# A change to a kernel

A Trainium2 kernel in raw Bass. Each change is traced through the code before it is run; then its result is given, and at the end why.

## The inputs

From the reference program:

~~~python
D_MODEL = 1024
BATCH = 1
SEQ = 512
DEPTH = 2
CHUNK = 64
Q_BLOCK = 128
HEAD_DIM = 64
N_HEADS_TOTAL = D_MODEL // HEAD_DIM
N_HEADS_B = N_HEADS_TOTAL // 4
N_HEADS_A = (N_HEADS_TOTAL - N_HEADS_B) // 2
N_HEADS_C = N_HEADS_TOTAL - N_HEADS_A - N_HEADS_B
DIFF_QK_DIM = HEAD_DIM // 2
DIFF_V_DIM = HEAD_DIM
WIDTH_A = N_HEADS_A * HEAD_DIM
WIDTH_B = N_HEADS_B * DIFF_V_DIM
WIDTH_C = N_HEADS_C * HEAD_DIM
B_QK_WIDTH = N_HEADS_B * 2 * DIFF_QK_DIM
D_MIX = WIDTH_A + WIDTH_B + WIDTH_C
IN_COLS = 3 * WIDTH_A + 2 * B_QK_WIDTH + WIDTH_B + 3 * WIDTH_C
LEFT_CHUNKS = 8
BAND = (LEFT_CHUNKS + 1) * CHUNK
REL_CLIP = 128
D_FF = 2816
NORM_EPS = 1e-6
NEG_INF = -1e30
FFN_RESIDUAL_WEIGHT = 0.5
N_META = 16
GROUP_HEAD_DIM = 64
D_MIX_2 = D_MODEL
ATTN_HEADS = 8
ATTN_HEAD_DIM = 64
D_ATTN = ATTN_HEADS * ATTN_HEAD_DIM
D_CONV = D_MIX_2 // 4
D_SC = D_MIX_2 - D_ATTN - D_CONV
CONV_KERNEL = 31
SC_KERNEL = 3
FFN_KERNEL = 3
RMS_EPS = 1e-6
LN_EPS = 1e-5
D_IN = sum(IN_SPLITS)
def setup_inputs(seed=0):
    out = dict(first_inputs(seed))
    for name, value in second_inputs(seed + 1).items():
        if name != "x":
            out[name + "_2"] = value
    return out
def setup_inputs(seed=0):
    import zlib
    import numpy as np
    out = dict(_drawn_inputs(seed))
    spreads = {}
    factors = {'diff_lambda_q1': 2.984,
     'diff_lambda_k1': 7.104,
     'a_dw_b_2': 4.28,
     'a_ln_g_2': 2.871,
     'a_ln_b_2': 8.0}
    for name, (base, spread) in spreads.items():
        noise = np.random.default_rng([zlib.crc32(name.encode()), seed]).standard_normal(out[name].shape)
        drawn = base * np.exp(spread * noise) if base else spread * noise
        out[name] = __import__('jax').numpy.asarray(drawn.astype(out[name].dtype))
    for name, factor in factors.items():
        out[name] = (out[name] * factor).astype(out[name].dtype)
    return out
~~~

## The kernel

This version passes the check below. Parts that the changes do not touch are left out, as marked.

~~~python
import math
from contextlib import ExitStack
import concourse.bass as bass
from concourse import mybir
F32 = mybir.dt.float32
F32R = mybir.dt.float32r
ALU = mybir.AluOpType
ACT = mybir.ActivationFunctionType
AX = mybir.AxisListType
P = 128
D = 1024
KD = D // P
FF = 2816
KF = FF // P
SEQ = 512
META = 16
LEAD = 4
LAYERS = 2
PAIR = 2 * P
QTM = (SEQ + META) // 2
# ... lines 21 to 25 left out
FFN_GRAN = UP_GRAN + DOWN_GRAN
# ... lines 27 to 57 left out
SPLIT2_DVE = 25
MIX2_GRAN = OUT2 + OUT_GRAN
TAPS = 31
QB = 5
# ... lines 62 to 66 left out
PAR_DWB, PAR_LNG, PAR_LNB, PAR_SUBLN, PAR_SCW = 176, 180, 184, 188, 190
# ... lines 68 to 76 left out
        self.tiles, self.tr = [], []
# ... lines 78 to 86 left out
        self.conv = conv
class Ffn:
    def __init__(self, gb, gb2, ev, hb, gate, up, upoff, down):
        self.gb, self.gb2, self.ev, self.hb = gb, gb2, ev, hb
# ... lines 91 to 95 left out
def schedule1():
    n = UNITS1
    steps = [Step() for s in range(n + LAG1 + 1)]
    for s, st in enumerate(steps):
        st.pv = []
# ... lines 101 to 107 left out
            st.pv = [s - LAG1 - 1]
            if st.pv[0] % 4 == 3:
                st.pairs = [st.pv[0] // 4]
# ... lines 111 to 122 stand in the diff
    return steps
def t_events1(steps):
    order = []
    for st in steps:
# ... lines 127 to 132 left out
    return {e: n for n, e in enumerate(order)}
# ... lines 134 to 150 left out
def schedule2():
    steps = [Step() for s in range(UNITS2 + 3)]
    items = [("h", g, hf, t) for g in range(8, PW2) for hf in range(2) for t in range(8)]
    for s, st in enumerate(steps):
        st.sc = s if s < UNITS2 else None
        st.tr = s - 2 if 2 <= s < UNITS2 + 2 else None
        st.pv = s - 3 if s >= 3 else None
        st.vt = s // QB if s % QB == 1 and s < UNITS2 else None
        st.sums = SUMS_STEP.get(s, (None, None, None))
        k = FILL2[s] if s < len(FILL2) else 0
        tiles, items = items[:k], items[k:]
        a, c = (k + 2) // 3, k - k // 3
        st.parts = [tiles[:a], tiles[a:c], tiles[c:]]
        st.pw = False
    assert not items
    steps[18].parts = [[("w", 0, 0), ("w", 0, 1)], [], [("w", 1, 0), ("w", 1, 1)]]
    steps[18].pw = True
    last = [("h", PW2 + 1, hf, t) for hf in range(2) for t in range(8)]
    steps[19].parts = [last[:6], last[6:11], last[11:]]
    steps[20].parts = [[], [("o", 0, 0)], [("o", 1, 0)]]
    steps[21].parts = [[], [("o", 0, 1), ("o", 1, 1)], [("o", 0, 6), ("o", 1, 6)]]
    steps[22].parts = [[("o", 0, 2), ("o", 1, 2)], [("o", 0, 4), ("o", 1, 4)], [("o", 0, 5), ("o", 1, 5)]]
    for st in steps:
        parts = [i for part in st.parts for i in part]
        st.halves = [(i[1], i[2]) for i in parts if i[0] == "h" and i[3] == 7]
        st.done = [g for g, hf in st.halves if hf == 1] + ([PW2] if ("w", 1, 1) in parts else [])
# ... lines 177 to 179 left out
    for st in steps:
# ... lines 181 to 188 left out
    return sum(k is not None for st in STEPS2[:step] for k in st.sums)
KIND = ["F1", "M1", "F1"] * LAYERS + ["M2", "F2"] * LAYERS
LAYER = [g // 3 for g in range(3 * LAYERS)] + [g // 2 for g in range(2 * LAYERS)]
# ... lines 192 to 194 left out
IN = [[(0, SEQ // 2), (SEQ // 2, SEQ // 2)] if k[1] == "1" else [(0, QTM), (QTM, QTM)] for k in KIND[:-1]]
# ... lines 196 to 207 left out
def pre(g, h):
    return 4 * g + h + 1
# ... lines 210 to 221 left out
def program(nc, I, out):
    with ExitStack() as ctx:
        def sb(name, shape, dt=F32):
# ... lines 225 to 227 left out
        TM = SEQ + META
        x = sb("x", [P, KD, TM])
        y = sb("y", [P, KD, TM])
        xhi, xlo = sb("xhi", [P, KD, TM], F32R), sb("xlo", [P, KD, TM], F32R)
        raw = [sb(f"raw{i}", [P, 1024]) for i in range(2)]
        whi = [sb(f"whi{i}", [P, 1024], F32R) for i in range(3)]
        wlo = [sb(f"wlo{i}", [P, 1024], F32R) for i in range(3)]
        SS = sb("S", [P, 6, TM + META])
        S = [SS[:, i, :] for i in range(6)]
# ... lines 237 to 239 left out
        ones = sb("ones", [P, SEQ])
        eps = sb("eps", [P, 1])
# ... lines 242 to 254 left out
        ps = ctx.enter_context(nc.psum_tensor("ps", [P, 8, 512], F32))
# ... lines 256 to 268 left out
        def ab(name, shape, dt=F32):
# ... lines 270 to 369 left out
            s.norm_sums = sem("norm_sums")
            s.norm_log = sem("norm_log")
# ... lines 372 to 431 left out
        CR = 2
        b1 = Stack(
            n=1, s=first_semaphores("b1",
                                    semaphores("b1")), T=SEQ, off=META, nh=1, TW=P, NT=4, GL=2 * FFN_GRAN + MIX1_GRAN,
            evf_layer=4 * UP_ITERS, conv=False)
        b2 = Stack(
            n=2, s=second_semaphores("b2", semaphores("b2")), T=TM, off=0, nh=2, TW=88, NT=6, GL=FFN_GRAN + MIX2_GRAN,
            evf_layer=2 * UP_ITERS, conv=True)
        last = Stack(
            n=2, s=b2.s, T=LEAD + SEQ, off=META - LEAD, nh=2, TW=b2.TW, NT=b2.NT, GL=b2.GL, evf_layer=b2.evf_layer,
            conv=True)
        def stack2(l):
            return last if l == LAYERS - 1 else b2
        def halves(b):
            return [(h * b.w, b.w) for h in range(b.nh)]
# ... lines 447 to 452 left out
        def load_raw(sp, b, g, slot, src, shape):
            sp.wait_ge(b.s.weights_split, g + 1)
            k, c = shape
            dst = raw[slot][:, 0:k * c].rearrange("p (k c) -> p k c", k=k)
            sp.dma_start(dst, src.rearrange("(k p) c -> p k c", p=P)).then_inc(b.s.weights_landed[slot], 16)
        def split_hi(act, b, g, g2, slot, n=1024, into=None):
            act.wait_ge(b.s.weights_landed[slot], 16 * g2 + 16)
            if into is None:
                act.wait_ge(b.s.granules_done, g + 1)
                into = whi[slot]
            act.activation(into[:, 0:n], raw[slot][:, 0:n], ACT.Copy).then_inc(b.s.weights_hi, 1)
        def split_lo(eng, b, g, slot, n=1024, handover=False, hi=None, lo=None):
            if handover:
                eng.wait_ge(b.s.weights_split, g + CR)
            eng.wait_ge(b.s.weights_hi, g + 1)
            hi, lo = (whi[slot], wlo[slot]) if hi is None else (hi, lo)
            eng.tensor_tensor(lo[:, 0:n], raw[slot][:, 0:n], hi[:, 0:n].bitcast(F32),
                              ALU.subtract).then_inc(b.s.weights_split, 1)
# ... lines 471 to 479 left out
        def home(g, m, q):
# ... lines 481 to 484 left out
            if m not in LATE[g] or (KIND[g][0] == "F" and q < 2):
                return whi[q % 2], wlo[q % 2]
            if KIND[g][0] == "F":
# ... lines 488 to 490 left out
            t = late1 if KIND[g] == "M1" else late2
            return t[:, 2 * j, :], t[:, 2 * j + 1, :]
        def obank(g, m, o):
            if KIND[g] == "M2":
                return 2 * (m % 2) + 4 * o
            return o if KIND[g] == "M1" and m == 0 else 4 * (m % 2) + 2 * o
        def sum_bank(g, what):
# ... lines 498 to 505 stand in the diff
        def xcols(g, h):
            t0, w = IN[g][h]
            return OFF[g] + t0, w
        def part_mm(pe, o, wh, wl, hi, lo, first, last):
            pe.matmul(o, wh, hi, start=first, stop=False)
            pe.matmul(o, wh, lo, start=False, stop=False)
            return pe.matmul(o, wl, hi, start=False, stop=last)
        def pe_post_sum(pe, g, h):
            t0, w = OUT[g][h]
            o = ps[:, sum_bank(g, "post 0") if h == 0 else sum_bank(g + 1, "post 1"), 0:w]
            if h == 0:
                pe.wait_ge(e.out_free, OUTS[g] + 3)
            pe.wait_ge(e.y_summed, ADDS[g + 1] - (2 if h == 0 and KIND[g][0] == "M" else 0))
            pe.matmul(o, ones[:, 0:P], acc[:, t0:t0 + w], start=True, stop=False)
            pe.wait_ge(e.y_squared, 8 * (g + 1) - (1 - h) * len(LATE[g]))
            pe.matmul(o, ones[:, 0:P], sq[0][:, t0:t0 + w], start=False, stop=False)
            pe.matmul(o, ones[:, 0:P], sq[1][:, t0:t0 + w], start=False, stop=True).then_inc(e.norm_sums, 1)
        def pe_pre_sum(pe, g, h):
            c0, w = xcols(g, h)
# ... lines 525 to 533 stand in the diff
            def tile(h, n, t):
                bank, wcol, c, start, stop = t
                t0, w = IN[g][h]
                ws = slice(wcol, wcol + P)
                return part_mm(pe, view(bank, h, not stop_any), whi[n][:, ws], wlo[n][:, ws], xhi[:, c, t0:t0 + w],
                               xlo[:, c, t0:t0 + w], start, stop)
            stop_any = any(t[4] for t in tiles[2])
            for h, (t0, w) in enumerate(IN[g]):
                pe.wait_ge(e.out_free, max(OUTS[g] - 1 + h, 0))
                for p in range(4):
                    now = [(n, t) for n in range(2) for t in tiles[n] if t[2] // 2 == p]
                    pe.wait_ge(e.x_hi, 8 * g + 4 * h + p + 1)
                    for n in range(2):
                        if h == 0 and any(n == i and t is tiles[n][0] for i, t in now):
                            pe.wait_ge(b.s.weights_split, gb + n + 1 + CR)
# ... lines 549 to 553 left out
                    for n, (bank, wcol, c, start, stop) in now:
                        ins = pe.matmul(view(bank, h), whi[n][:, wcol:wcol + P], xlo[:, c, t0:t0 + w],
                                        start=False, stop=stop)
                        if h == 1 and (bank, wcol, c, start, stop) == tiles[n][-1]:
                            ins.then_inc(b.s.granules_done, 1)
                    if h == 0 and p == 1 and g > 0:
                        pe_post_sum(pe, g - 1, 1)
                if h == 0:
                    pe.wait_ge(b.s.weights_split, gb + 2 + 1 + CR)
                    if g == 0:
                        pe.wait_ge(e.x_new, 7)
# ... lines 565 to 586 stand in the diff
            t0, w = OUT[g][h]
            act_norm(act, post(g, h), sum_bank(g, "post 0") if h == 0 else sum_bank(g + 1, "post 1"),
# ... lines 589 to 595 stand in the diff
            act.wait_ge(e.x_new, 8 * g + 4 * h + p + 1)
            for c in (2 * p, 2 * p + 1):
                ins = act.activation(xhi[:, c, t0:t0 + w], x[:, c, c0:c0 + w], ACT.Copy, scale=gain(col, LAYER[g], c))
            ins.then_inc(e.x_hi, 1)
        def act_x_square(act, g, h, p):
            c0, w = xcols(g, h)
            act.activation(y[:, 2 * p:2 * p + 2, c0:c0 + w], x[:, 2 * p:2 * p + 2, c0:c0 + w],
                           ACT.Square).then_inc(e.x_squared, 1)
        def dve_x_lo(dve, g, col, h, p):
            t0, w = IN[g][h]
            c0, _ = xcols(g, h)
# ... lines 607 to 613 left out
        def dve_x_sum(dve, g, h, ch):
            c0, w = xcols(g, h)
            dve.wait_ge(e.x_squared, 8 * g + 4 * h + 4)
            for n in (4, 2):
                a = y[:, 0:n, c0:c0 + w]
                ch(dve.tensor_tensor(a, a, y[:, n:2 * n, c0:c0 + w], ALU.add))
                ch.wait()
            dve.tensor_tensor(y[:, 0, c0:c0 + w], y[:, 0, c0:c0 + w], y[:, 1, c0:c0 + w],
                              ALU.add).then_inc(e.x_summed, 1)
        def pool_y(pool, b, g):
            def add(dst, src):
                pool.tensor_tensor(dst, dst, src, ALU.add).then_inc(e.y_summed, 1)
# ... lines 626 to 642 left out
        def act_yevac(act, b, g, m, post_col):
            for o in range(2):
# ... lines 645 to 647 left out
                dst = acc if c == 0 else sq[c % 2]
                act.activation(tview(b, dst[:, 0:b.T]), pview(b, obank(g, m, o)),
                               ACT.Square).then_inc(e.y_squared, 1)
            for o in range(2):
                c = 2 * m + o
                ins = act.activation(tview(b, y[:, c, OFF[g]:OFF[g] + b.T]), pview(b, obank(g, m, o)), ACT.Copy,
                                     scale=gain(post_col, LAYER[g], c))
            ins.then_inc(e.out_free, 1)
        def act_ypart(act, b, g, gb, nq, m, h, post_col):
# ... lines 657 to 660 left out
            else:
                act.wait_ge(b.s.granules_done, gb + nq * (m + 1) + CR)
# ... lines 663 to 670 left out
            for o in range(2):
                c = 2 * m + o
                ins = act.activation(y[:, c, y0:y0 + w], ps[:, b0 + o * step, 0:w], ACT.Copy,
                                     scale=gain(post_col, LAYER[g], c))
            ins.then_inc(e.out_free, 1)
        def dve_edge(dve, g, ch, factor, nxt, third=None):
            for h in range(2):
                t0, w = OUT[g][h]
                c0, _ = ycols(g, h)
# ... lines 680 to 688 left out
                for p in range(4):
                    x2 = x[:, 2 * p:2 * p + 2, c0:c0 + w]
# ... lines 691 to 695 left out
                        third()
                    if nxt is not None and p > 0:
                        dve_x_lo(dve, g + 1, nxt, h, p - 1)
# ... lines 699 to 706 stand in the diff
            for i, n_ in enumerate(P1):
                sp.dma_start(prow[0][16 * i:16 * i + 16, :], rows(n_)).then_inc(s_ld[0], 16)
            load_raw(sp, b, f.gb(0) + 1, 1, up_rows(0, 1), (4, PAIR))
# ... lines 710 to 712 left out
            for i, n_ in enumerate(["diff_lambda_q1", "diff_lambda_k1", "diff_lambda_q2", "diff_lambda_k2"]):
# ... lines 714 to 720 left out
        def sp_ffn(sp, b, l, f, first=False):
            def up_rows(i, q):
                W = f.gate if q < 2 else f.up
                return W[bass.ds(l * D + (q % 2) * 512, 512), bass.ds(i * PAIR + f.upoff * (q // 2), PAIR)]
# ... lines 725 to 729 left out
            if first:
                sp.wait_ge(s_revd, 16)
                b0 = rev_dram[0:1, P - 1:P]
                src = bass.AP(tensor=b0.tensor, offset=b0.offset, ap=[[640, 12], [-1, P], [1, SEQ]])
                sp.dma_start(tbias_dram, src).then_inc(s_tbias, 16)
            for m in range(DOWN_PAIRS):
# ... lines 736 to 742 stand in the diff
            if first:
# ... lines 744 to 749 stand in the diff
                    if apart:
                        for h, (t0, w) in enumerate(IN[0]):
                            ins = part_mm(pe, ps[:, bank + h, 0:w], whi[q % 2][:, wcol:wcol + P],
                                          wlo[q % 2][:, wcol:wcol + P], xhi[:, k, t0:t0 + w], xlo[:, k, t0:t0 + w],
                                          False, kk == 3)
                        continue
                    ins = tile_mm(pe, b, bank, q % 2, wcol,
                                  xhi[:, k, :], xlo[:, k, :], first and kk == 0, not first and kk == 3)
            ins.then_inc(b.s.granules_done, 1)
        def pe_out(pe, b, g, gb, qs, hi, lo, ready=None, second=None, begun=0):
            nq = len(qs)
            for m in range(begun, LATE[g][0]):
# ... lines 762 to 765 left out
                for q, kn in enumerate(qs):
                    pe.wait_ge(b.s.weights_split, gb + nq * m + q + 1 + CR)
# ... lines 768 to 774 left out
                    ins.then_inc(b.s.granules_done, 1)
            pe_late(pe, b, g, gb, [range(4 * q, 4 * q + kn) for q, kn in enumerate(qs)], hi, lo)
        def pe_late(pe, b, g, gb, qs, hi, lo):
            nq = len(qs)
            whole = 2 if KIND[g][0] == "F" else 0
            def tile(h, m, q, k, o):
                t0, w = OUT[g][h]
                wcol = (k % 4) * PAIR + o * P
                wh, wl = home(g, m, q)
                return part_mm(pe, ps[:, obank(g, m, o) + h, 0:w], wh[:, wcol:wcol + P], wl[:, wcol:wcol + P],
                               hi[:, k, t0:t0 + w], lo[:, k, t0:t0 + w], q == 0 and k == qs[0][0],
                               q == nq - 1 and k == qs[-1][-1])
            for q in range(whole):
# ... lines 788 to 790 left out
                pe.wait_ge(b.s.weights_split, gb + nq * m + q + 1 + CR)
# ... lines 792 to 795 left out
                ins.then_inc(b.s.granules_done, 1)
            for h in range(2):
                n = 0
                for m in LATE[g]:
                    if h == 0 and not whole:
                        pe.wait_ge(e.out_free, OUTS[g] + m - 1)
                    for q in range(whole, nq):
                        if h == 0:
                            pe.wait_ge(b.s.weights_split, gb + nq * m + q + 1 + CR)
# ... lines 805 to 810 left out
                        if h == 1:
                            ins.then_inc(b.s.granules_done, 1)
                    if h == 0:
                        ins.then_inc(e.part_done, 1)
        def pe_ffn(pe, b, g, f):
# ... lines 816 to 826 stand in the diff
            pe.wait_ge(b.s.hidden_free, f.ev(l) + 2 * UP_ITERS - 1 + CR)
            pe_out(pe, b, g, f.gb(l) + UP_GRAN, DOWN_Q, hhi, hlo,
                   lambda k: pe.wait_ge(b.s.hidden_lo, f.hb(l) + k + 1),
                   lambda: pe.wait_ge(b.s.hidden_free, f.ev(l) + 2 * UP_ITERS + CR))
        def act_ffn(act, b, g, f):
            l = LAYER[g]
# ... lines 833 to 835 left out
            def first_tap(i, up):
                for o in range(2):
                    act.wait_ge(b.s.up_in, 2 * f.hb(l) + 4 * i + 2 * up + o + 1)
                    act.activation(S[2 + 2 * up + o][:, 0:b.T], S[o][:, 2:2 + b.T], ACT.Copy,
                                   scale=tap(l, 2, 2 * i + o, up)).then_inc(b.s.last_tap, 1)
# ... lines 841 to 873 left out
        def out_hi(act, b, g, gb, gb2, qs, j):
# ... lines 875 to 881 left out
            if KIND[g][0] == "F":
                act.wait_ge(b.s.granules_done, gb + nq * late + {0: -1, 1: 0, 2: 1, 3: 1, 4: 2, 5: 2}[q] + CR)
            elif m == 1:
                act.wait_ge(b.s.granules_done, gb - (1 - q) + CR)
            elif m == late and q == 0:
                act.wait_ge(b.s.pv_done, (LAYER[g] + 1) * (UNITS1 if b.n == 1 else UNITS2))
            split_hi(act, b, gb + j, gb2 + j // 2, j % 2, n, into)
        def act_out(act, b, g, gb, gb2, qs, first=2):
# ... lines 890 to 894 left out
            def next_hi(j):
                if g + 1 < NSTAGES:
                    if j < 2:
                        act.wait_ge(b.s.granules_done, gb + nq * DOWN_PAIRS - 6 + j + 1 + CR)
                    first_hi(act, g + 1, j)
            for j in range(nq * late):
# ... lines 901 to 911 left out
                if j % nq == nq - 1:
                    act.wait_ge(b.s.granules_done, gb + j + 1 + CR)
# ... lines 914 to 947 left out
        def first_hi(act, g, j):
            b = b1 if KIND[g][1] == "1" else b2
            gb, gb2 = GB[KIND_AT[g]], GB2[KIND_AT[g]]
            split_hi(act, b, gb(LAYER[g]) + j, gb2(LAYER[g]) + j // 2, j % 2, into=whi[j])
# ... lines 952 to 962 stand in the diff
                                      ALU.mult).then_inc(b.s.up_in, 1)
                dve.wait_ge(b.s.up_in, 2 * f.hb(l) + 4 * i + 2 * up + 2)
                dve.sem_inc(b.s.hidden_free, 1)
# ... lines 966 to 979 left out
            def gate(i):
                dve.wait_ge(b.s.granules_done, gb + 4 * i + 2 + CR)
# ... lines 982 to 988 left out
            def up(i):
                dve.wait_ge(b.s.granules_done, gb + 4 * i + 4 + CR)
# ... lines 991 to 1004 left out
                lo_split(i + 1, 2)
# ... lines 1006 to 1009 left out
                for o in range(2):
                    dve.wait_ge(b.s.hidden_hi, f.hb(l) + 2 * i + o + 1)
                    h = bass.ds(2 * i + o, 1)
# ... lines 1013 to 1019 stand in the diff
                    ch(dve.memset(S[o][:, 0:2], 0.0))
            gate(0)
            lo_split(1, 0)
            lo_split(1, 1)
# ... lines 1024 to 1026 left out
            per = 6 if b.conv else 2
            with dve.Fori(1, UP_ITERS) as i:
                base, n0 = ch.base, ch.n
                ch.base = base + (i - 1) * per
                lo_split(i, 3)
# ... lines 1032 to 1038 left out
        def dve_out(dve, b, g, gb, qs, ch, first=2):
# ... lines 1040 to 1043 left out
            if KIND[g][1] == "1" and g + 1 < NSTAGES and KIND[g + 1][1] == "2":
                dve.wait_ge(b1.s.weights_split, LAYERS * b1.GL + CR)
                dve.sem_inc(b2.s.weights_split, CR)
# ... lines 1047 to 1054 left out
        def act_first(act):
# ... lines 1056 to 1064 left out
            act.sem_inc(b1.s.weights_landed[0], 16)
            act.activation(whi[2][:, :], raw2[:, :], ACT.Copy).then_inc(b1.s.weights_hi, 1)
# ... lines 1067 to 1083 left out
        mgb = lambda l: l * b1.GL + FFN_GRAN
# ... lines 1085 to 1087 left out
        def sp_mix1(sp, l):
            b = b1
            for p in range(8):
                for j in range(3):
                    g = 3 * p + j
                    src = win1[bass.ds(l * D, D), QKV1[p][j]:QKV1[p][j] + P]
                    load_raw(sp, b, mgb(l) + g, g % 2, src, (8, P))
                if p == 1:
                    sp.wait_ge(e.norm_sums, pre(3 * l + 1, 1))
# ... lines 1097 to 1102 left out
        def sp_wout(sp, b, l, gb, W):
            for m in range(DOWN_PAIRS):
                for q in range(2):
                    src = W[bass.ds(l * D + q * 512, 512), m * PAIR:(m + 1) * PAIR]
# ... lines 1107 to 1114 left out
        def pe_mix1(pe, l):
            b, s = b1, b1.s
            sub = l * 3 + 1
            U = l * UNITS1
            TE = l * len(TEV1)
            def gtile(g, t):
                if t == 0:
                    pe.wait_ge(s.weights_split, mgb(l) + g + 1 + CR)
# ... lines 1123 to 1125 left out
                if t == 7:
                    ins.then_inc(s.granules_done, 1)
            def otile(g, t):
                q = g - 24
                o, kk = (t // 4, t % 4) if q == 0 else (t % 2, t // 2)
                if t == 0:
                    pe.wait_ge(s.weights_split, mgb(l) + g + 1 + CR)
# ... lines 1133 to 1142 left out
                if t == 7:
                    ins.then_inc(s.granules_done, 1)
            def fill(tiles):
                for g, t in tiles:
                    (gtile if g < 24 else otile)(g, t)
# ... lines 1148 to 1194 left out
            def norm_sums(c):
# ... lines 1196 to 1200 left out
                pe_constants(pe)
            pe_first(pe, b, sub, mgb(l), [[(gbank1(g), t * P, t, t == 0, t == 7) for t in range(8)] for g in range(3)])
            for st in STEPS1:
# ... lines 1204 to 1211 stand in the diff
                    fill(st.parts[0])
                for u in st.pv:
                    pv(u)
                for u in st.tr:
                    ptrans(u, 1)
                if st.sc != 0:
                    fill(st.parts[1])
                if st.extra is not None:
                    norm_sums(0)
# ... lines 1221 to 1229 left out
        def act_mix1(act, l):
            b, s = b1, b1.s
            sub = l * 3 + 1
# ... lines 1233 to 1256 left out
            def exps(u):
# ... lines 1258 to 1267 left out
                for h in range(2):
                    act.wait_ge(s.max_done, l * MAX1 + 12 + 2 * (u - 12) + h + 1)
                    for m in range(2):
                        ins = act.activation(m1.w[u % 3][:, 2 * m + h, 0:n], ps[:, sbank(u, h, m), 0:n], ACT.Exp,
                                             bias=m1.nmax[u % 3][:, 2 * h + m:2 * h + m + 1],
# ... lines 1273 to 1276 left out
            def sigmoids(u):
# ... lines 1278 to 1283 left out
                act.activation(w[:, 2:4, 0:n], S_, ACT.Sigmoid, scale=-1.0).then_inc(s.exp_done, 1)
# ... lines 1285 to 1289 left out
            for n_step, st in enumerate(STEPS1):
# ... lines 1291 to 1313 left out
                if st.extra is not None:
                    for c in range(2):
                        act.wait_ge(s.transposed, TE + TEV1["x", c] + 1)
                        act.activation(m1.rb[:, c, :], ps[:, 2, :], ACT.Ln, bias=eps[:, :],
                                       scale=1.0 / 64).then_inc(s.transposed_out, 1)
                    act.wait_ge(s.transposed_out, TE + TEV1["x", 1] + 2)
                    act.activation(m1.rb[:, :, :], m1.rb[:, :, :], ACT.Exp, scale=-0.5).then_inc(s.b_act_steps, 1)
                if n_step == B_NORM + 2:
                    act.wait_ge(s.b_scaled, l + 1)
                    for c in range(2):
                        ins = act.activation(m1.ohi[:, 3 + c, :], m1.ob[:, c, :], ACT.Copy,
                                             scale=par[:, bass.ds(l + PAR_SUBLN, 1)])
                    ins.then_inc(s.b_hi, 1)
            act_out(act, b, sub, mgb(l) + 24, mgb2(l) + 12, OUT_Q)
        def dve_mix1(dve, l, ch):
            b, s = b1, b1.s
            sub = l * 3 + 1
            U = l * UNITS1
            TE = l * len(TEV1)
            def evac(g):
                p, j = divmod(g, 3)
                dve.wait_ge(s.granules_done, mgb(l) + g + 1 + CR)
                dst = (m1.q, m1.k, m1.vt)[j][p % 2]
# ... lines 1337 to 1339 left out
            dve.wait_ge(e.norm_made, pre(sub, 1))
# ... lines 1341 to 1416 left out
            for n_step, st in enumerate(STEPS1):
# ... lines 1418 to 1436 left out
                if n_step == B_NORM + 3:
                    dve.wait_ge(s.b_scaled, l + 1)
                    dve.wait_ge(s.b_hi, l + 1)
                    dve.scalar_tensor_tensor(out=m1.olo[:, 3:5, :], in0=m1.ob[:, :, :],
                                             scalar=par[:, bass.ds(l + PAR_SUBLN, 1)],
                                             in1=m1.ohi[:, 3:5, :].bitcast(F32), op0=ALU.mult,
# ... lines 1443 to 1450 stand in the diff
            ev=lambda l: l * b2.evf_layer, hb=lambda l: l * KF,
            gate=I["ffn_w_up_2"].rearrange("l d f -> (l d) f"), up=I["ffn_w_up_2"].rearrange("l d f -> (l d) f"),
            upoff=FF, down=I["ffn_w_down_2"].rearrange("l f d -> (l f) d"))
        g2b = lambda l: l * b2.GL
        g2b2 = lambda l: l * (b2.GL // 2)
# ... lines 1456 to 1459 left out
        def sp_mix2(sp, l):
            for g in range(OUT2):
# ... lines 1462 to 1464 left out
                c0 = COLS2[col2(g)]
                row = l * D if c0 else l * KD * P
                load_raw(sp, b2, g2b(l) + g, g % 2, win2[bass.ds(row, D), c0:c0 + P], (8, P))
            for m in range(DOWN_PAIRS):
                for j, q in enumerate(OUT2_ORDER):
                    src = wout2[bass.ds(l * D + q * 512, 512), m * PAIR:(m + 1) * PAIR]
                    load_raw(sp, b2, g2b(l) + OUT2 + 2 * m + j, j, src, (4, PAIR))
        def n_of(g):
            return 512 if g == PW2 else 1024
        def gbank(g):
            return {2: 4, 3: 6}.get(g, 2 if g < 8 and g % 2 == 0 else 0)
# ... lines 1476 to 1487 left out
        def pe_mix2(pe, l):
            b, s = b2, b2.s
            sub = 3 * LAYERS + 2 * l
# ... lines 1491 to 1493 left out
            def gtile(g, t):
                if t == 0:
                    pe.wait_ge(s.weights_split, g2b(l) + g + 1 + CR)
# ... lines 1497 to 1499 left out
                if t == 7:
                    ins.then_inc(s.granules_done, 1)
            def htile(g, hf, t):
                if t == 0:
                    if hf == 0:
                        pe.wait_ge(s.weights_split, g2b(l) + g + 1 + CR)
# ... lines 1506 to 1517 left out
                if t == 7:
                    ins.then_inc(s.half_done if hf == 0 else s.granules_done, 1)
            def wtile(o, k):
                if k == 0 and o == 0:
                    pe.wait_ge(s.weights_split, g2b(l) + PW2 + 1 + CR)
# ... lines 1523 to 1527 left out
                if k == 1:
                    ins.then_inc(s.granules_done if o else s.pw_done, 1)
# ... lines 1530 to 1534 left out
            def otile(o, k):
                if o == 0:
                    pe.wait_ge(s.weights_split, g2b(l) + OUT2 + OUT2_ORDER.index(k // 4) + 1 + CR)
# ... lines 1538 to 1543 left out
            def scores(u):
# ... lines 1545 to 1552 left out
                parts = [(0, min(n, SEQ), 0)] + ([(SEQ, n, 1)] if n > SEQ else [])
# ... lines 1554 to 1581 left out
            def ptrans(u, h, n_step):
# ... lines 1583 to 1586 left out
                if h == 0:
                    bank, c0 = tail_bank(qb)
# ... lines 1589 to 1595 left out
            def pv(u):
# ... lines 1597 to 1602 left out
                c0 = P * max(qb - 1, 0)
# ... lines 1604 to 1610 left out
            def sums(k, n_step):
# ... lines 1612 to 1625 left out
                for bank, (t0, w) in zip((SUMS_BANK, SUMS_BANK + 1), halves(b)):
                    for j, src in enumerate(srcs):
                        ins = pe.matmul(ps[:, bank, 0:w], mat[:, 0:P], src[:, t0:t0 + w],
                                        start=(j == 0), stop=(j == len(srcs) - 1))
                ins.then_inc(s.sums_done, 1)
            def fill(items):
# ... lines 1632 to 1646 stand in the diff
                    ptrans(st.tr, 0, n_step)
                if st.sc is not None:
                    scores(st.sc)
                fill(st.parts[0])
# ... lines 1651 to 1656 left out
                fill(st.parts[1])
# ... lines 1658 to 1667 left out
            ins.then_inc(s.granules_done, 1)
            pe.wait_ge(s.weights_split, g2b(l) + OUT2 + 2 + 1 + CR)
# ... lines 1670 to 1678 left out
            ins.then_inc(s.granules_done, 2)
            pe.wait_ge(s.weights_split, g2b(l) + OUT2 + 3 + 1 + CR)
# ... lines 1681 to 1683 left out
            ins.then_inc(s.granules_done, 1)
            pe_late(pe, b, sub, g2b(l) + OUT2, [range(4 * q, 4 * q + 4) for q in OUT2_ORDER], m2.ohi, m2.olo)
        def act_mix2(act, l):
            b, s = b2, b2.s
            sub = 3 * LAYERS + 2 * l
# ... lines 1689 to 1700 left out
            act.activation(m2.e, m2.e, ACT.Exp, scale=-1.0).then_inc(s.forget_steps, 1)
            act.wait_ge(s.forget_steps, l * 3 + 2)
            act.activation(m2.e, m2.e, ACT.Ln, bias=1.0).then_inc(s.forget_steps, 1)
# ... lines 1704 to 1714 left out
            def transposed(v, h):
# ... lines 1716 to 1719 left out
                if h == 0:
                    src = ps[0:2 * META, 6, 0:P] if qb == QB - 1 else ps[0:2 * META, 2, 3 * P:4 * P]
# ... lines 1722 to 1733 left out
            def exps(u):
# ... lines 1735 to 1739 left out
                for h in range(2):
                    ins = act.activation(m2.w[u % 3][:, h, 0:n], sv(u)[:, h, :], ACT.Exp,
                                         bias=m2.nmax[u % 3][:, h:h + 1], scale=1.0,
                                         accum_out=m2.sums[u % 3][:, h:h + 1])
                ins.then_inc(s.exp_done, 1)
            def outputs(v):
                p, qb, t0, nq, n = unit2(v)
                if qb in (0, QB - 1):
                    act.wait_ge(s.pv_done, U + v + 1)
                    dst, src = (y[:, p, 0:META], ps[:, 3, 0:META]) if qb == 0 else (y[:, p, META:TM], ps[:, 3, :])
                    act.activation(dst, src, ACT.Copy).then_inc(s.o_hi_out, 1)
# ... lines 1751 to 1768 left out
            def inverse(k):
                if k is None or k == "mean":
                    return
                dst = (m2.lrs if k == "variance" else head_tile(k))[:, 0:TM]
                act.wait_ge(s.sums_done, XE + SUMS2.index(k) + 1)
                act.activation(tview(b, dst), pview(b, SUMS_BANK), ACT.Ln,
                               bias=lneps[:, :] if k == "variance" else eps[:, :],
                               scale=1.0 / 256 if k == "variance" else 1.0 / 64).then_inc(s.sums_read, 1)
                act.wait_ge(s.sums_read, XE + SUMS2.index(k) + 2)
                act.activation(dst, dst, ACT.Exp, scale=-0.5).then_inc(s.norm_made, 1)
            def hi(c):
                act.wait_ge(s.head_scaled, l * 8 + HEADS_ORDER.index(c) + 1)
                act.activation(m2.ohi[:, c, :], y[:, c, :], ACT.Copy,
                               scale=gain(PAR_HEADG, l, c)).then_inc(s.head_hi, 1)
# ... lines 1783 to 1834 left out
        def dve_mix2(dve, l, ch):
# ... lines 1836 to 1857 left out
            def evac(g):
# ... lines 1859 to 1862 left out
                dst = tview(b, target(g))
# ... lines 1864 to 1870 left out
            def evac_half(g, hf):
# ... lines 1872 to 1878 left out
                dst = target(g)[:, t0:t0 + w]
# ... lines 1880 to 1903 left out
            def depthwise(n):
                for t, c in DW_OPS[dw_at[0]:dw_at[0] + n]:
                    w = par[:, bass.ds(l * 2 * TAPS + (PAR_DW + 2 * t + c), 1)]
                    src, dst = apad[:, c, t:t + TM], aconv[:, c, :]
# ... lines 1908 to 1922 left out
            dve.wait_ge(e.norm_made, pre(sub, 1))
# ... lines 1924 to 1965 left out
            for n_step, st in enumerate(STEPS2):
# ... lines 1967 to 2004 left out
                if n_step in OUT_STEP:
                    j = OUT_STEP[n_step]
                    hi_, lo_ = home(sub, 1, j % 2)
                    split_lo(dve, b, g2b(l) + OUT2 + j, j % 2, hi=hi_, lo=lo_)
                for c in LO_STEP.get(n_step, ()):
                    lo(c)
            assert dw_at[0] >= len(DW_OPS)
            lo(7)
            mul(3)
# ... lines 2014 to 2021 stand in the diff
        GB = {"f1": f1.gb, "m1": mgb, "f2": f2.gb, "m2": g2b, "f": fg.gb}
        GB2 = {"f1": f1.gb2, "m1": mgb2, "f2": f2.gb2, "m2": g2b2, "f": fg.gb2}
        def rows(name):
# ... lines 2025 to 2029 left out
        PSIZE = [96, 106, 124, 88, 88, 88]
        PCOL = [0, 96, 202, 326, 414, 502]
# ... lines 2032 to 2049 left out
        def pool_setup(pool):
# ... lines 2051 to 2053 left out
            pool.wait_ge(b1.s.weights_split, 2 + CR)
            pool.wait_ge(b1.s.weights_hi, 3)
            pool.tensor_tensor(wlo[2][:, :], raw2[:, :], whi[2][:, :].bitcast(F32),
                               ALU.subtract).then_inc(b1.s.weights_split, 1)
# ... lines 2058 to 2081 left out
        def dve_setup(dve, ch):
            dve.memset(ones[:, :], 1.0).then_inc(s_ones, 1)
            dve.memset(eps[:, :], EPS).then_inc(s_ones, 1)
            dve.memset(lneps[:, :], LN_EPS).then_inc(s_ones, 1)
            dve.sem_inc(b1.s.weights_split, CR)
# ... lines 2087 to 2090 left out
            dve.sem_inc(b1.s.o_lo_out, 1)
            dve.wait_ge(s_ones, 3)
            def copies(h, ps_):
                for p in ps_:
                    dve.wait_ge(s_xt, 4 * h + p + 1)
                    c0, w = xcols(0, h)
# ... lines 2097 to 2104 left out
            split_lo(dve, b1, 1, 1, handover=True)
# ... lines 2106 to 2110 left out
                dve_x_lo(dve, 0, col, 1, p)
            dve.wait_ge(s_xt, 2 * 4 + 1)
            ch(dve.tensor_copy(x[:, :, 0:META], ps[:, 1, 0:KD * META].rearrange("p (k t) -> p k t", k=KD)))
# ... lines 2114 to 2121 stand in the diff
                              ALU.mult).then_inc(s_rev, 1)
            dve.wait_ge(s_ld[4], 64)
            for i in range(2):
# ... lines 2125 to 2141 left out
        def act_setup(act):
# ... lines 2143 to 2146 left out
            act.sem_inc(b2.s.sums_read, 1)
            act.sem_inc(b2.s.half_out, 1)
# ... lines 2149 to 2161 left out
        def pe_setup(pe):
            pe.sem_inc(b1.s.granules_done, CR)
            pe.sem_inc(b2.s.granules_done, CR)
# ... lines 2165 to 2185 left out
            for i in range(1, 6):
                n_ = PSIZE[i]
                c0 = PCOL[i] - PSIZE[0]
                pe.transpose(ps[:, 3, c0:c0 + n_], prow[i][0:n_, :], ident[0:n_, 0:n_]).then_inc(s_pt, 1)
# ... lines 2190 to 2290 left out
~~~

## The check

Each version is built for the chip and then run in the instruction-level simulator with its race detector on. The run must end, and the outputs must be finite and agree with the reference within bounds. A version can fail by a data race, a semaphore race, a deadlock, NaN or inf, wrong values, a read of memory that it has not written, or a refusal by the build. The simulator fills memory that was never written with NaN and refuses most reads of bytes that still belong to an earlier tile. The race detector takes semaphore waits and drains, with what follows from them, as order. Queue order serves between TensorE's matmuls and transposes, except in the row-tile case below; on another engine it does not order a compute instruction's write after an earlier compute instruction's read, whatever the distance. It also counts as data races, when nothing orders them, two engines on one PSUM bank and 32-partition quadrant, reads included; two matmuls from different row tiles of one tiling mode into one bank and quadrant; and two Pool instructions in which different Q7 cores both read or both write the same 16 partitions, the cores being counted from each operand's start partition. A wait on an engine's compute instruction covers its earlier compute instructions. Most reads of SBUF or PSUM bytes last written under another tensor's name are refused, padding included.

## Change 1, to the kernel above

~~~diff
--- before.py
+++ after.py
@@ -111,12 +111,13 @@
     for p in range(7):
         tiles = [(3 * p + 3 + j, t) for j in range(3) for t in range(8)]
         for i in range(4):
-            steps[4 * p + i].tiles = tiles[6 * i:6 * i + 6]
+            n = ([0, 8, 14, 19, 24] if p == 0 else [0, 6, 12, 18, 24])[i:i + 2]
+            steps[4 * p + i].tiles = tiles[n[0]:n[1]]
     tiles = OUT_TILES
     for i, k in enumerate(OUT_FILL):
         steps[28 + i].tiles, tiles = tiles[:k], tiles[k:]
     for st in steps:
-        st.parts = [st.tiles[0:2], st.tiles[2:4], st.tiles[4:6]]
+        st.parts = [st.tiles[0:2], st.tiles[2:4], st.tiles[4:]]
         st.done_in = [[g for g, t in part if t == 7] for part in st.parts]
         st.done = [g for part in st.done_in for g in part]
     steps[B_NORM].extra = "norm"
@@ -498,8 +499,11 @@
             if what == "post 0":
                 return 0
             n = {"post 1": 0, "pre 0": 1, "pre 1": 2}[what]
-            return {"F1": (1, 3, 1), "M1": (6, 4, 6), "M2": (6, 6, 7), "F2": (6, 6, 7), None: (4, 4, 4)}[
+            return {"F1": (1, 3, 1), "M1": (6, 4, 6), "M2": (6,), "F2": (6,), None: (4,)}[
                 KIND[g] if g < NSTAGES else None][n]
+        def spare(g, h):
+            w = IN[g][h][1]
+            return ps[:, 2 * h:2 * h + 2, w:w + w // 2]
         def ycols(g, h):
             t0, w = OUT[g][h]
             return OFF[g] + t0, w
@@ -525,9 +529,15 @@
             pe.wait_ge(e.x_summed, 2 * g + h + 1)
             if g > 0:
                 pe.wait_ge(e.norm_log, post(g - 1, 1))
-            pe.matmul(ps[:, sum_bank(g, f"pre {h}"), 0:w], ones[:, 0:P], y[:, 0, c0:c0 + w],
-                      start=True, stop=True).then_inc(e.norm_sums, 1)
-        def pe_first(pe, b, g, gb, tiles, rest=()):
+            if KIND[g][1] == "1":
+                pe.matmul(ps[:, sum_bank(g, f"pre {h}"), 0:w], ones[:, 0:P], y[:, 0, c0:c0 + w],
+                          start=True, stop=True).then_inc(e.norm_sums, 1)
+                return
+            for i in range(2):
+                ins = pe.matmul(spare(g, h)[:, i, :], ones[:, 0:P], y[:, 0, c0 + i * (w // 2):c0 + (i + 1) * (w // 2)],
+                                start=True, stop=True)
+            ins.then_inc(e.norm_sums, 1)
+        def pe_first(pe, b, g, gb, tiles):
             def view(bank, h, apart=False):
                 t0, w = IN[g][h]
                 return ps[:, bank, t0:t0 + w] if b.nh == 1 and not apart else ps[:, bank + h, 0:w]
@@ -565,22 +575,15 @@
                 half = len(tiles[2]) // 2
                 for t in tiles[2][:half]:
                     tile(h, 2, t)
-                if h == 1:
-                    pe_pre_sum(pe, g, 0)
                 for t in tiles[2][half:]:
                     ins = tile(h, 2, t)
-                if h == 1:
-                    pe_pre_sum(pe, g, 1)
-            for h in range(2):
-                if rest:
-                    pe.wait_ge(e.norm_log, pre(g, h))
-                for t in rest:
-                    ins = tile(h, 2, t)
             ins.then_inc(b.s.granules_done, 1)
+            pe_pre_sum(pe, g, 0)
         def act_norm(act, idx, bank, dst):
-            w = dst.shape[1]
             act.wait_ge(e.norm_sums, idx)
-            act.activation(dst, ps[:, bank, 0:w], ACT.Ln, bias=eps[:, :], scale=1.0 / D).then_inc(e.norm_log, 1)
+            src, log = (ps[:, bank, 0:dst.shape[1]], dst) if isinstance(bank, int) else (
+                bank, dst.rearrange("p (a t) -> p a t", a=2))
+            act.activation(log, src, ACT.Ln, bias=eps[:, :], scale=1.0 / D).then_inc(e.norm_log, 1)
             act.wait_ge(e.norm_log, idx)
             act.activation(dst, dst, ACT.Exp, scale=-0.5).then_inc(e.norm_made, 1)
         def act_post_norm(act, g, h):
@@ -589,7 +592,7 @@
                      bc[:, t0:t0 + w])
         def act_pre_norm(act, g, h):
             t0, w = IN[g][h]
-            act_norm(act, pre(g, h), sum_bank(g, f"pre {h}"), r[:, t0:t0 + w])
+            act_norm(act, pre(g, h), sum_bank(g, f"pre {h}") if KIND[g][1] == "1" else spare(g, h), r[:, t0:t0 + w])
         def act_x_hi(act, g, col, h, p):
             t0, w = IN[g][h]
             c0, _ = xcols(g, h)
@@ -699,8 +702,9 @@
                 if nxt is not None:
                     dve_x_lo(dve, g + 1, nxt, h, 3)
             if nxt is not None:
-                for h in range(2):
-                    dve_x_sum(dve, g + 1, h, ch)
+                dve_x_sum(dve, g + 1, 0, ch)
+                fourth_lo(dve, g + 1)
+                dve_x_sum(dve, g + 1, 1, ch)
         def sp_first(sp, b, f, up_rows):
             sp.dma_start(xin[:, 0:2, :], tokens[:, 0:2, :]).then_inc(s_ld[1], 16)
             load_raw(sp, b, f.gb(0), 0, up_rows(0, 0), (4, PAIR))
@@ -736,7 +740,7 @@
                 for q, k in enumerate(DOWN_Q):
                     src = f.down[bass.ds(l * FF + q * 512, k * P), m * PAIR:(m + 1) * PAIR]
                     load_raw(sp, b, f.gb(l) + UP_GRAN + 6 * m + q, q % 2, src, (k, PAIR))
-        def pe_up_granule(pe, b, l, f, i, q):
+        def pe_up_granule(pe, b, l, f, i, q, between=None):
             g = f.gb(l) + 4 * i + q
             pe.wait_ge(b.s.weights_split, g + 1 + CR)
             first = q % 2 == 0
@@ -744,6 +748,8 @@
                 pe.wait_ge(b.s.hidden_free, f.ev(l) + 2 * i + q // 2 + 1)
             apart = isinstance(i, int) and not b.conv
             for o in range(2):
+                if o == 1 and between is not None:
+                    between()
                 for kk in range(4):
                     k = 4 * (q % 2) + kk
                     bank, wcol = 4 * (q // 2) + 2 * o, kk * PAIR + o * P
@@ -816,11 +822,8 @@
             l = LAYER[g]
             tiles = [[(4 * (q // 2) + 2 * o, kk * PAIR + o * P, 4 * (q % 2) + kk, q % 2 + kk == 0, q == 1 and kk == 3)
                       for kk in range(4) for o in range(2)] for q in range(3)]
-            rest = []
-            if b.conv:
-                tiles[2], rest = tiles[2][0::2], tiles[2][1::2]
-            pe_first(pe, b, g, f.gb(l), tiles, rest)
-            pe_up_granule(pe, b, l, f, 0, 3)
+            pe_first(pe, b, g, f.gb(l), tiles)
+            pe_up_granule(pe, b, l, f, 0, 3, lambda: pe_pre_sum(pe, g, 1))
             with pe.Fori(1, UP_ITERS) as i:
                 for q in range(4):
                     pe_up_granule(pe, b, l, f, i, q)
@@ -952,11 +955,14 @@
         def first_lo(dve, g, j):
             b = b1 if KIND[g][1] == "1" else b2
             split_lo(dve, b, GB[KIND_AT[g]](LAYER[g]) + j, j % 2, hi=whi[j], lo=wlo[j])
+        def fourth_lo(dve, g):
+            b = b1 if KIND[g][1] == "1" else b2
+            split_lo(dve, b, GB[KIND_AT[g]](LAYER[g]) + 3, 1, handover=(g == 0))
         def dve_ffn(dve, b, g, f, ch):
             l = LAYER[g]
             gb = f.gb(l)
             def lo_split(i, q):
-                split_lo(dve, b, gb + 4 * i + q, q % 2, handover=(g == 0 and isinstance(i, int) and q == 3))
+                split_lo(dve, b, gb + 4 * i + q, q % 2)
             def conv(i, up):
                 for o in range(2):
                     dve.tensor_tensor(tview(b, S[o][:, 2:2 + b.T]), pview(b, 4 * up + 2 * o), tview(b, r[:, 0:b.T]),
@@ -1013,7 +1019,6 @@
                     dve.tensor_tensor(hlo[:, h, 0:b.T].rearrange("p a t -> p (a t)"), S[4 + o][:, 0:b.T],
                                       hhi[:, h, 0:b.T].rearrange("p a t -> p (a t)").bitcast(F32),
                                       ALU.subtract).then_inc(b.s.hidden_lo, 1)
-            lo_split(0, 3)
             dve.wait_ge(e.norm_made, pre(g, 1))
             if b.conv:
                 for o in range(2):
@@ -1204,8 +1209,9 @@
                 for u in st.tr:
                     ptrans(u, 0)
                 if st.sc == 0:
-                    for part in st.parts:
-                        fill(part)
+                    fill(st.tiles[:4])
+                    pe_pre_sum(pe, sub, 1)
+                    fill(st.tiles[4:])
                 if st.sc is not None:
                     scores(st.sc)
                 if st.sc != 0:
@@ -1443,8 +1449,8 @@
                                              op1=ALU.subtract).then_inc(s.b_lo, 1)
             dve_out(dve, b, sub, mgb(l) + 24, OUT_Q, ch)
         def pool_mix1(pool, l):
-            for g in range(3, 26):
-                split_lo(pool, b1, mgb(l) + g, g % 2, handover=(g == 3))
+            for g in range(4, 26):
+                split_lo(pool, b1, mgb(l) + g, g % 2, handover=(g == 4))
         fg = Ffn(
             gb=lambda l: l * b2.GL + MIX2_GRAN,
             gb2=lambda l: l * (b2.GL // 2) + MIX2_GRAN // 2,
@@ -1632,15 +1638,10 @@
                 for kind, *a in items:
                     {"h": htile, "w": wtile, "o": otile}[kind](*a)
             pe_first(pe, b, sub, g2b(l), [[(gbank(g), t * P, t, t == 0, t == 7) for t in range(8)] for g in range(3)])
-            pe.wait_ge(s.weights_split, g2b(l) + 3 + 1 + CR)
-            for h, (t0, w) in enumerate(halves(b)):
-                pe.wait_ge(e.norm_log, pre(sub, h))
+            for g in range(3, 8):
                 for t in range(8):
-                    ins = part_mm(pe, ps[:, gbank(3) + h, 0:w], whi[1][:, t * P:t * P + P], wlo[1][:, t * P:t * P + P],
-                                  xhi[:, t, t0:t0 + w], xlo[:, t, t0:t0 + w], t == 0, t == 7)
-            ins.then_inc(s.granules_done, 1)
-            for g in range(4, 8):
-                for t in range(8):
+                    if g == 3 and t == 4:
+                        pe_pre_sum(pe, sub, 1)
                     gtile(g, t)
             for n_step, st in enumerate(STEPS2):
                 if st.tr is not None:
@@ -2014,8 +2015,8 @@
             lo(3)
             dve_out(dve, b, sub, g2b(l) + OUT2, OUT_Q, ch, 4)
         def pool_mix2(pool, l):
-            for g in range(3, SPLIT2_DVE):
-                split_lo(pool, b2, g2b(l) + g, g % 2, n_of(g), handover=(g == 3))
+            for g in range(4, SPLIT2_DVE):
+                split_lo(pool, b2, g2b(l) + g, g % 2, n_of(g), handover=(g == 4))
         KIND_AT = ["f1", "m1", "f2"] * LAYERS + ["m2", "f"] * LAYERS
         PRE = {"f1": PAR_FF1PRE, "m1": PAR_MIXPRE, "f2": PAR_FF2PRE, "m2": PAR_MIXPRE2, "f": PAR_FFPRE2}
         POST = {"f1": PAR_FF1POST, "m1": PAR_MIXPOST, "f2": PAR_FF2POST, "m2": PAR_MIXPOST2, "f": PAR_FFPOST2}
@@ -2114,8 +2115,9 @@
             dve.wait_ge(s_pt, 6)
             dve.tensor_copy(par[:, PSIZE[0]:PCOL[5] + PSIZE[5]],
                             ps[:, 3, 0:PCOL[5] + PSIZE[5] - PSIZE[0]]).then_inc(s_pc, 1)
-            for h in range(2):
-                dve_x_sum(dve, 0, h, ch)
+            dve_x_sum(dve, 0, 0, ch)
+            fourth_lo(dve, 0)
+            dve_x_sum(dve, 0, 1, ch)
             dve.wait_ge(s_ld[3], 16)
             dve.tensor_copy(rev[:, 640 - 257:640], relin[:, ::-1]).then_inc(s_rev, 1)
             dve.tensor_scalar(rev[:, 0:640 - 257], ones[0:12, 0:640 - 257], relin[:, 256:257], None,
~~~

### Trace

1. Hunks in order.
 - `schedule1`: the p=0 tiles are cut at 0, 8, 14, 19, 24 instead of every 6; the third part becomes `[4:]`.
 - `sum_bank`: stack-2 kinds keep only "post 1" (M2 6, F2 6, None 4). New `spare(g, h)` = banks 2h and 2h+1, columns w to w+w/2.
 - `pe_pre_sum`: kinds ending in 2 write two half-width matmuls into `spare`.
 - `pe_first`: `rest` is gone, pre-sum 0 goes at the end, pre-sum 1 leaves.
 - `act_norm`, `act_pre_norm`: accept a two-bank view.
 - `dve_edge`, `dve_setup`: `fourth_lo` between the two `dve_x_sum` calls.
 - `pe_up_granule`: `between` runs before o=1.
 - `pe_ffn`: all eight granule-2 tiles go to `pe_first`; pre-sum 1 runs inside granule 3.
 - `dve_ffn`: `lo_split(0, 3)` and its handover are removed.
 - `pe_mix1`: pre-sum 1 after four tiles of granule 3.
 - `pool_mix1`, `pool_mix2`: start at 4.
 - `pe_mix2`: granule 3 goes through `gtile`, with pre-sum 1 at t=4.

2. Shapes. QTM = 528/2 = 264, so `spare` covers columns 264:396, inside 512. If the last stage takes halves of 516, w=258 gives 258:387. Each matmul stays in one bank. `y[:, 0, c0+i*(w//2):...]` covers w exactly since 264 and 258 are even. ACT reads [P,2,132] and writes `r` rearranged to the same shape. The operands are legal.

3. Does `start=True` clear an open group? In F2 the gate uses banks 0 to 3 and stops at q==1, kk==3, before either pre-sum. Open groups sit in 4 to 7. In M2, `gbank` gives 2, 0, 4 for granules 0 to 2, plus h; granules 0 and 1 are complete when banks 0 to 3 are touched, and granule 3 is open in 6 and 7. The Trainium skill's PSUM page says `first_mm` clears bits and not data, so gate data in columns 0:264 survives. For F1, the sums use banks 3 and 1, while the gate is in 0 and 2 and the apart up tiles in 4 to 7. No open group is hit.

4. Bank collisions around `spare`. ACT reads banks 0,1 for h=0 while PE writes 4 to 7, then 2,3. ACT next reads 2,3 while PE is in 6,7. In F2, PE returns to bank 0 only after `hidden_free` for the gate evacuation, and DVE evacuates after `dve.wait_ge(e.norm_made, pre(g, 1))`. That wait covers both Ln reads. In M2 the DVE also waits `norm_made, pre(sub, 1)`. Granule 4 reuses bank 2; its wait on the evacuation would be in the omitted lines of `gtile`, and granule 4 already used that path.

5. M2 granule 3 in banks 6,7 lost its `norm_log, pre(sub, h)` waits. Those sums have left banks 6,7. The remaining user is "post 1" in bank 6, and `pe_pre_sum(g, 0)` waits `e.norm_log, post(g - 1, 1)` before granule 3. This closes. Whether `gtile`'s omitted lines accept g=3 is not visible.

6. F2 bank 6 in `pe_first`. At h=0, p=1, `pe_post_sum(g-1, 1)` writes bank 6 and ACT's Ln reads it. Granule 2, o=1, h=0 now writes bank 6 after p=3; before, it was in `rest` behind `norm_log`. Is it ordered after ACT's read? PE in between waits x_hi for p=2 and p=3 and `weights_split, gb + 2 + 1 + CR`. If ACT issues `act_post_norm(g-1, 1)` before x_hi of h=0, p=3, the x_hi wait covers the Ln; the same holds if `third()` runs in the h=1 half of `dve_edge`. Both placements are left out. The norm cannot come before x_hi p=1, because PE needs that first, and a norm after p=3 would leave DVE idle before its h=1 half. The order is plausible but not shown. The evacuation side is closed by `out_free >= OUTS[g] - 1`.

7. Granule 3 split, semaphore side. For g>0 the DVE made the previous split, as the old `lo_split(0, 3)` had no handover there. For g=0, `handover=True` waits 3+CR, which includes the Pool's granule 2. Pool at g=4 waits gb+4+CR, so all four earlier splits are done. Increments stay in order. `wlo[1]` is free because `weights_hi` follows ACT's `granules_done, g + 1` wait, which with CR=2 is granule 1 done.

8. Is there a cycle? DVE: x_sum 0, `fourth_lo` (needs ACT hi of granule 3), x_sum 1. PE: pre-sum 0 needs x_sum 0 and, for g > 0, `norm_log` at `post(g - 1, 1)`; pre-sum 1 needs half of granule 3 and x_sum 1. ACT hi of granule 3 needs granule 1 done, reached at h=1, p=3, before any pre-sum. Raw slot 1 needs only granule 1 split. So ACT can serve it before or after pre-norm 0. If ACT's omitted lines put it after pre-norm 1, all stages hang. No printed ACT line shows that order. In setup, `fourth_lo(dve, 0)` precedes the lambda work, with the same dependence on unseen ACT and SP order.

9. `norm_sums` values. pre = 4g+h+1, so pre-sum 0 then pre-sum 1 still come in count order after post(g-1, 1), for which `pe_pre_sum` waits on `norm_log`.

10. M1 schedule. Step 0 holds tiles 0:8, all of granule 3; step 1 holds granule 4 t 0 to 5; step 2 holds 14:19, finishing granule 4; step 3 holds 19:24, finishing granule 5. The last block p=6 is unchanged, ending at index 24. Every tile appears once. In step 0, PE fills `tiles[:4]`, pre-sum 1, `tiles[4:]`, then scores, so granule 3 is complete on PE before scores. SP loads granules 3, 4, 5 before waiting `norm_sums, pre(.., 1)`, which needs only granule 3, so there is no cycle. Pre-sum 1 uses bank 6 in the middle of granule 3. `gbank1(3)` is left out; the former code wrote granule 3 right after that sum with no printed norm wait, which points to a different bank.

11. The sources of the later pre-sum 1. `y` row 0 is written by x_sum 1, awaited through `x_summed, 2*g+h+1`. SP's wait on `norm_sums` still guards whatever it does next. DVE's FFN and mixer work waits `norm_made, pre(g, 1)`.

12. Weighing. No certain fault appears in the printed lines. The riskiest access is F2's bank 6 at h=0 next to the "post 1" Ln, possibly closed by `pe.wait_ge(e.x_hi, 8 * g + 4 * h + p + 1)` at p=3 if ACT places the norm earlier. Next is a hang if ACT makes granule 3's high part after pre-norm 1. The new bank plan, handovers and counts agree throughout, so a pass is forecast, with a race as the main alternative.

Verdict before the run: it passes the check (chance of passing: 63 in 100).

### Result

The version failed with a data race.

~~~text
PsumBankConflict: PSUM bank conflict (core 0): PE WRITE(ps) and the earlier Activation READ(ps) both use PSUM bank 6, partitions 0-31, and nothing orders them: the earlier instruction is Activation instruction #1493 and engine PE is only synchronized with Activation instructions through #1492.
Prior Instruction I-4021 : ACT Activation wait:S[norm_sums]>=28 out=[dt.float32@S_set+2984:[[3264, 128], [1, 264]]] in=[dt.float32@ps_set+3072:[[4096, 128], [1, 264]], dt.float32@eps_set:[[1, 128], [1, 1]], 0.0009765625, 0] func=ActivationFunctionType.Ln  update:S[norm_log]++1
Current Instruction I-18737 :  PE Matmult out=[dt.float32@ps_set+3072:[[4096, 128], [1, 264]]] in=[dt.float32r@xhi_set:[[4224, 128], [1, 264]], dt.float32r@whi2_set+128:[[1024, 128], [1, 128]]] start_tensor_calc=True stop_tensor_calc=False tile_size=(128, 128) tile_position=(0, 0) 
~~~

## Trying a fix

Step 6 found this. Matmult I-18737 writes bank 6 (3072 = 6 * 512) with whi2 column 128: granule 2, o=1, h=0. The Ln I-4021, Activation #1493, waits norm_sums 28, just below pre(7, 0) = 29, so g=7; PE knows only #1492. PE needs norm_log.

~~~diff
--- before.py
+++ after.py
@@ -573,4 +573,6 @@
                     if g == 0:
                         pe.wait_ge(e.x_new, 7)
+                    if KIND[g] == "F2":
+                        pe.wait_ge(e.norm_log, post(g - 1, 1))
                 half = len(tiles[2]) // 2
                 for t in tiles[2][:half]:
~~~

The wait puts the Ln before both F2 stages' first write to bank 6. No cycle should follow: its sum is issued at h=0, p=1, the h=0 tiles of granule 2 signal nothing, and the h=1 input needs this norm anyway. M2's granule 3 tiles reach bank 6 only after pe_pre_sum's equal wait. The stages before g=7 apparently ran clean; what remains is a hidden fault in F2's spare banks or the narrower last stack. Chance of passing: 85 in 100.

The patched version passed the check.

The pass confirms that the added wait orders the pair; the patched version was not run on a chip. It cures the fault and keeps the change. It gives up the overlap of the Ln with granule 2's h=0 tiles for bank 4, which did not need it; a wait before the first o=1 tile would spare only the first of them, because the list alternates o=0 and o=1; sparing all four would also need the o=0 tiles to come first. "first write to bank 6" is false: `pe_post_sum` writes it earlier. That h=1 needs this norm rests on left-out lines.

## Why change 1 failed

The check and the Trainium skill's PSUM page give the rule: two engines on one bank and quadrant need order. For stack 2 the old `pe_ffn` put granule 2's o=1 tiles in `rest`, behind `pe.wait_ge(e.norm_log, pre(g, h))`; the change removed both. The `norm_log` wait in `pe_pre_sum` comes after the tiles. A chip would be harmed if the two meet: `PSUM_COLLISION`, and the matmul can overwrite columns 0:264 before the Ln reads them.

The trace in hindsight. Step 6 found the exact pair but let it go. It said "a norm after p=3 would leave DVE idle before its h=1 half. The order is plausible but not shown". Idle time orders nothing. It let the x_hi waits of h=0 cover the Ln on the condition that ACT issues the norm before x_hi of h=0, p=3, but no printed line sets that order, and the run shows that PE's waits do not reach the Ln. The diff removed the `norm_log` waits around `rest`, and nothing printed replaced them before the bank 6 tiles, while F2 kept 6 for "post 1". That should have made a race the leading forecast. Step 12 ranked it below a pass.

Step 5 holds for M2: `pe_pre_sum` waits for the post norm before granule 3 enters bank 6. The same wait comes too late for F2's granule 2, a contrast the trace did not draw. The hang raised in step 8 is not real: the patched version keeps `fourth_lo` where it is and passes.

To carry over. When a change folds deferred matmuls back into the main group and drops their waits, find for each PSUM bank and quadrant they write the last access, read or write, of each other engine, and require an order, such as a wait that covers that access, before the first tile into that bank and quadrant; expected timing or idleness is not such an order.
